# A change to a kernel

A Trainium2 kernel in raw Bass. Each change is traced through the code before it is run; then its result is given, and at the end why.

## The inputs

From the reference program:

~~~python
D_MODEL = 1024
BATCH = 1
SEQ = 512
DEPTH = 2
DEC_BATCH = 8
DEC_SEQ = 1
PAST_LEN = 4096
PAGE_SIZE = 128
CHUNK = 128
A_GROUPS = 4
D_A = D_MODEL // 2
A_GROUP_DIM = D_A // A_GROUPS
D_B = D_MODEL // 2
CONV_B_WIDTH = 3
D_C = D_MODEL // 2
CONV_C_WIDTH = 31
N_BRANCHES = 3
D_BR = D_MODEL // 2
D_IN = 2 * D_A + 3 * D_B + 2 * D_C + N_BRANCHES * D_MODEL
N_KEYS = 128
N_EXPERTS = N_KEYS * N_KEYS
PEER_HEADS = 8
PEER_TOPK = 16
D_KEY = 256
D_KEY_HALF = D_KEY // 2
PEER_BLOCK = 128
EPS = 1e-6
kernel_name = "gated_branch_chunkmlp_shortconv_conformer_peer_decode"
_drawn_inputs = setup_inputs
def setup_inputs(seed: int = 0) -> dict:
    key = jax.random.key(seed)
    ks = jax.random.split(key, 30)
    f32 = jnp.float32
    nrm = lambda k, shape, s: jax.random.normal(k, shape, f32) * s
    return {
        "x_prompt": nrm(ks[0], (BATCH, SEQ, D_MODEL), 1.0),
        "x_sample": nrm(ks[1], (DEC_BATCH, DEC_SEQ, D_MODEL), 1.0),
        "c_prompt": nrm(ks[2], (BATCH, D_MODEL), 1.0),
        "c_sample": nrm(ks[3], (DEC_BATCH, D_MODEL), 1.0),
        "state_conv_b": nrm(ks[4], (DEPTH, DEC_BATCH, CONV_B_WIDTH - 1, D_B), 0.5),
        "state_conv_c": nrm(ks[5], (DEPTH, DEC_BATCH, CONV_C_WIDTH - 1, D_C), 0.5),
        "norm_g": 1.0 + nrm(ks[6], (DEPTH, 2, D_MODEL), 0.1),
        "final_g": 1.0 + nrm(ks[7], (D_MODEL,), 0.1),
        "ada_w": nrm(ks[8], (DEPTH, D_MODEL, 6 * D_MODEL), 0.5 * D_MODEL ** -0.5),
        "ada_b": nrm(ks[9], (DEPTH, 6 * D_MODEL), 0.05),
        "w_in": nrm(ks[10], (DEPTH, D_MODEL, D_IN), D_MODEL ** -0.5),
        "ln_a_g": 1.0 + nrm(ks[11], (DEPTH, D_A), 0.1),
        "ln_a_b": nrm(ks[12], (DEPTH, D_A), 0.1),
        "w_spatial": nrm(ks[13], (DEPTH, A_GROUPS, CHUNK, CHUNK), CHUNK ** -0.5),
        "b_spatial": 1.0 + nrm(ks[14], (DEPTH, A_GROUPS, CHUNK), 0.1),
        "conv_b_w": nrm(ks[15], (DEPTH, CONV_B_WIDTH, D_B), CONV_B_WIDTH ** -0.5),
        "conv_c_w": nrm(ks[16], (DEPTH, CONV_C_WIDTH, D_C), CONV_C_WIDTH ** -0.5),
        "conv_c_b": nrm(ks[17], (DEPTH, D_C), 0.1),
        "ln_c_g": 1.0 + nrm(ks[18], (DEPTH, D_C), 0.1),
        "ln_c_b": nrm(ks[19], (DEPTH, D_C), 0.1),
        "w_branch": nrm(ks[20], (DEPTH, N_BRANCHES, D_BR, D_MODEL), D_BR ** -0.5),
        "w_out": nrm(ks[21], (DEPTH, D_MODEL, D_MODEL), D_MODEL ** -0.5),
        "peer_w_query": nrm(ks[22], (DEPTH, D_MODEL, PEER_HEADS * D_KEY), D_MODEL ** -0.5),
        "peer_sub_keys": nrm(ks[23], (DEPTH, PEER_HEADS, 2, N_KEYS, D_KEY_HALF), D_KEY_HALF ** -0.5),
        "peer_u": nrm(ks[24], (DEPTH, N_EXPERTS, D_MODEL), D_MODEL ** -0.5),
        "peer_v": nrm(ks[25], (DEPTH, N_EXPERTS, D_MODEL), PEER_HEADS ** -0.5),
    }
def setup_inputs(seed=0):
    import zlib
    import numpy as np
    out = dict(_drawn_inputs(seed))
    spreads = {}
    factors = {'b_spatial': 2.833, 'ln_c_g': 2.865, 'ln_c_b': 3.403}
    for name, (base, spread) in spreads.items():
        noise = np.random.default_rng([zlib.crc32(name.encode()), seed]).standard_normal(out[name].shape)
        drawn = base * np.exp(spread * noise) if base else spread * noise
        out[name] = __import__('jax').numpy.asarray(drawn.astype(out[name].dtype))
    for name, factor in factors.items():
        out[name] = (out[name] * factor).astype(out[name].dtype)
    return out
~~~

## The kernel

This version passes the check below. Parts that the changes do not touch are left out, as marked.

~~~python
from contextlib import ExitStack
import concourse.bass as bass
from concourse import mybir
F32 = mybir.dt.float32
F32R = mybir.dt.float32r
U32 = mybir.dt.uint32
ALU = mybir.AluOpType
ACT = mybir.ActivationFunctionType
AX_X = mybir.AxisListType.X
P = 128
D = 1024
KC = D // P
SEQ = 512
NS = 8
T = SEQ + NS
HT = T // 2
H1P = SEQ - HT
NC = 1 + NS
DEPTH = 2
BC = 4
WB, WC = 3, 31
EPS = 1e-6
NMOD = 6 * KC
HEADS, TOPK = 8, 16
HP = 2 * HEADS
NBLK = 128
ND = 392
GT = T - ND
RT_TOK, RT_N = 98, 4
# ... lines 30 to 32 left out
GB = 56
GBN = ND // GB
NSUB = ND // GS
PICKS = HEADS * TOPK
ROWS = 5
NEG = -3.0e38
T_V, T_U, T_B, T_C, T_BB, T_BR, T_O, T_Q, T_EU, T_ED = 0, 4, 8, 16, 24, 28, 64, 72, 88, 216
NT = T_ED + NBLK
RAW_PER_SLOT = NT // 4
# ... lines 42 to 57 stand in the diff
NM = M_ED + NBLK
G_BR, G_O, G_Q, G_EU, G_ED = 24, 72, 80, 96, 224
NG = G_ED // 2
G_FROM = ROUTED * PIECES
G_END = G_FROM + NSUB
# ... lines 63 to 70 left out
assert [k for b in range(NBLK) for k in adds_at(b)] == list(range(PICKS))
# ... lines 72 to 83 left out
        self.eng, self.sem, self.n = eng, sem, 0
# ... lines 85 to 97 left out
UPDATE_ORDER = (4, 5, 6, 7, 0, 1, 2, 3)
def build(nc, stream, x_t, c_t, final_g, ada_params, params, hist_b, hist_c, sub_keys,
          y_out, v_out, hb_p, hb_s, hc_p, hc_s):
    hidden_dram = nc.dram_tensor("hidden_dram", (P, NBLK, ND), F32).ap()
    gate_dram = nc.dram_tensor("gate_dram", (GBN, P, NBLK, GB), F32).ap()
    hid_tok = nc.dram_tensor("hid_tok", (P, NBLK, GT), F32).ap()
    rows_v = stream.rearrange("l n p k m -> (l n p) (k m)")
    hid_elems = hid_tok.rearrange("p j t -> (p j t)").unsqueeze(1)
    stream = stream.rearrange("l n p k m -> (l n) p k m")
    with ExitStack() as ctx:
        def sb(stack, name, shape, dt=F32):
            return stack.enter_context(nc.sbuf_tensor(name, shape, dt))
        def sem(name):
            return ctx.enter_context(nc.semaphore(name))
        raw = sb(ctx, "raw", [P, 4, KC, P])
        w_hi = sb(ctx, "w_hi", [P, 4, KC, P], F32R)
        w_lo = sb(ctx, "w_lo", [P, 4, KC, P], F32R)
        a_hi = sb(ctx, "a_hi", [P, KC * T], F32R)
        a_lo = sb(ctx, "a_lo", [P, KC * T], F32R)
        x = sb(ctx, "x", [P, KC, T])
        par = sb(ctx, "par", [P, NPAR])
        ada_par = sb(ctx, "ada_par", [P, DEPTH, NMOD + 2 * KC])
        ada_row = sb(ctx, "ada_row", [NC, 512])
        cond_silu = sb(ctx, "cond_silu", [P, KC, NC])
        mod = sb(ctx, "mod", [P, NMOD, NC])
        mod_scale = sb(ctx, "mod_scale", [P, 2, KC, NC])
        fin_g = sb(ctx, "fin_g", [P, KC])
        ident = sb(ctx, "ident", [P, P])
# ... lines 126 to 131 stand in the diff
        first = ExitStack()
        cond = sb(first, "cond", [P, KC, NC])
        iota_u = sb(first, "iota_u", [P, P], U32)
        own_row_u = sb(first, "own_row_u", [P, 1], U32)
        first.close()
# ... lines 137 to 158 left out
        ada_raw = sb(trunk, "ada_raw", [P, 2, KC, P])
# ... lines 160 to 177 left out
        acc_tok = sb(peer, "acc_tok", [P, D])
# ... lines 179 to 217 left out
        gate_buf = sb(gs, "gate_buf", [P, NBLK, GB])
# ... lines 219 to 222 left out
        hid_in01 = sb(down, "hid_in01", [P, 2, 4, ND])
        gate_in01 = sb(down, "gate_in01", [P, 2, GBN, 4 * GB])
# ... lines 225 to 229 left out
        third.close()
        peer.close()
        pg = ctx.enter_context(nc.psum_tensor("pg", [P, 2, 2, 512], F32))
        pm = ctx.enter_context(nc.psum_tensor("pm", [P, 4, 512], F32))
        raw_in = [sem(f"raw_in{s}") for s in range(4)]
# ... lines 235 to 240 stand in the diff
        passed = sem("passed")
        silu_ready = sem("silu_ready")
        ada_used, ada_row_ready, ada_prod, mod_taken = (sem(n) for n in ("ada_used", "ada_row_ready", "ada_prod", "mod_taken"))
        sq_ready, sq_used = sem("sq_ready"), sem("sq_used")
        std_ready, nb_ready, hi_of_nb, a_part = (sem(n) for n in ("std_ready", "nb_ready", "hi_of_nb", "a_part"))
# ... lines 246 to 248 left out
        v_prod, v_gelu, v_stats, v_std, v_ready = (sem(n) for n in ("v_prod", "v_gelu", "v_stats", "v_std", "v_ready"))
# ... lines 250 to 261 left out
        x_mid, x_upd, x_smp = sem("x_mid"), sem("x_upd"), sem("x_smp")
# ... lines 263 to 272 left out
        down_done, smp_prod = sem("down_done"), sem("smp_prod")
        down_in = [sem(f"down_in{b}") for b in range(3)]
        gated, ghi_ready, g_ready = sem("gated"), sem("ghi_ready"), sem("g_ready")
        y_fin, y_done = sem("y_fin"), sem("y_done")
        counts_from_one = [mod_taken, lo_ready, *pg_free, s_prod, s_copied, *hid_out, g_out, rt_ready, rt_prod]
        counts_from_two = [g_free, g_prod]
        own_act, own_dve, own_pool = sem("own_act"), sem("own_dve"), sem("own_pool")
# ... lines 280 to 286 left out
        def gated_parts(g):
            if g % 2:
                return tuple(t[:, 0:4 * ND].rearrange("p (j t) -> p j t", j=4) for t in (a_hi, a_lo))
            return h_hi0, h_lo0
        def group_in(g):
            return (hid_in2, gate_in2) if g % 3 == 2 else (hid_in01[:, g % 3], gate_in01[:, g % 3])
        def bank(d):
            return pg[:, d // 2, d % 2] if d < 4 else pm[:, d - 4]
        def samples(t):
# ... lines 296 to 303 stand in the diff
        def _(sp):
            for count in counts_from_one:
                sp.sem_inc(count, 1)
            for count in counts_from_two:
# ... lines 308 to 310 left out
            for b in range(FIRST_BATCHES):
                sp.dma_start(first_tiles[b], stream[4 * b:4 * b + 4].rearrange("n p k m -> p n k m")).then_inc(first_in[b], 16)
# ... lines 313 to 316 left out
            def load(l, r, s):
                sp.dma_start(raw[:, s], stream[bass.ds(l * (NMOD + NT) + r, 1)].rearrange("o p k m -> p (o k) m")
                             ).then_inc(raw_in[s], 16)
            for l in range(DEPTH):
                if l == 0:
                    sp.dma_start(fin_g[:, :], final_g).then_inc(fin_in, 16)
                    sp.wait_ge(ada_used, 4)
                for s in range(4):
                    if l:
                        sp.wait_ge(lo_ready, l * NT + (s - 3) + 1)
                    load(l, NMOD + s, s)
                with sp.Fori(1, (T_EU + 8) // 4) as i:
                    for s in range(4):
                        sp.wait_ge(lo_ready, l * NT + i * 4 + (s - 3) + 1)
                        load(l, i * 4 + (NMOD + s), s)
                with sp.Fori(0, NBLK // 4) as i:
                    for s in range(4):
                        sp.wait_ge(lo_ready, l * NT + i * 4 + (T_EU + 8 + s - 3) + 1)
                        load(l, i * 4 + (NMOD + T_EU + 8 + s), s)
                        sp.wait_ge(hid_ready, l * NBLK + i * 4 + (s + 1))
                        sp.dma_start(hidden_dram[:, bass.ds(i * 4 + s, 1), :].rearrange("p o t -> p (o t)"), hid[:, s, 0:ND]).then_inc(hid_out[s], 16)
                        sp.dma_start(hid_tok[:, bass.ds(i * 4 + s, 1), :].rearrange("p o t -> p (o t)"), hid[:, s, ND:T]).then_inc(hid_out[s], 16)
                with sp.Fori((T_ED + 8) // 4, NT // 4) as i:
                    for s in range(4):
                        sp.wait_ge(lo_ready, l * NT + i * 4 + (s - 3) + 1)
                        load(l, i * 4 + (NMOD + s), s)
# ... lines 343 to 347 left out
        def _(pool):
            own = Steps(pool, own_pool)
            own.do(pool.memset(ident[:, :], 0.0))
            own.do(pool.memset(ones[:, :], 1.0))
            own.do(pool.memset(eps_t[:, :], EPS))
            own.do(pool.memset(base_v[:, :], float((NMOD + T_ED) * P)))
# ... lines 354 to 356 left out
            own.do(pool.affine_select(out=ident[:, :], in_=ident[:, :], compare_op=ALU.not_equal, fill=1.0,
# ... lines 358 to 363 left out
            for l in range(DEPTH):
                if l:
                    pool.wait_ge(x_upd, l * KC)
                    pool.wait_ge(x_smp, l)
                pool.sem_inc(passed, 1)
# ... lines 369 to 374 left out
                if l == 0:
                    pool.wait_ge(ada_used, 4 * FIRST_BATCHES)
# ... lines 377 to 381 left out
                pool.sem_inc(passed, 1)
# ... lines 383 to 388 left out
                pool.sem_inc(passed, 1)
                pool.dma_start(v_out[bass.ds(l, 1)].rearrange("o s d -> (o s) d"), v_tok[P - NS:P, 4, :]).then_inc(early_out, 16)
                pool.wait_ge(cin_ready, l + 1)
                pool.sem_inc(passed, 1)
# ... lines 393 to 396 left out
                pool.sem_inc(passed, 1)
# ... lines 398 to 411 left out
                pool.sem_inc(passed, 1)
                pool.dma_start(keys[:, :, :], sub_keys[bass.ds(l, 1)].rearrange("o p h n -> p (o h) n")).then_inc(keys_in, 16)
                def gather_row(k):
                    pool.wait_ge(row_used, l * PICKS + (k + 1))
                    pool.sem_inc(passed, 1)
# ... lines 417 to 427 left out
                pool.sem_inc(passed, 1)
# ... lines 429 to 433 left out
                for s in range(4):
                    pool.wait_ge(hid_out[s], (l + 1) * (32 * NBLK // 4) + 1)
                pool.sem_inc(passed, 1)
# ... lines 437 to 442 left out
            pool.wait_ge(early_out, DEPTH * 16 * (2 + BC))
            pool.wait_ge(late_out, DEPTH * 16 * (1 + BC))
        @block.scalar
        def _(act):
# ... lines 447 to 451 left out
            def read_product(l, m, g, dst, func, **kw):
                act.wait_ge(prod, l * NM + m)
                for h in range(2):
                    own.do(act.activation(dst(h), pg[:, g % 2, h, 0:HT], func, **kw))
                own.settle()
                act.sem_inc(pg_free[g % 2], 1)
            def square(l, base, n):
                k = n if base else UPDATE_ORDER[n]
                if n >= 2:
                    act.wait_ge(sq_used, l * (2 * KC) + (base * KC + n - 1))
                if l and base == 0:
                    act.wait_ge(x_upd, (l - 1) * KC + n + 1)
                    if n == 0:
                        act.wait_ge(x_smp, l)
                act.activation(sq[:, n % 2, :], x[:, k, :], ACT.Square).then_inc(sq_ready, 1)
            def std(l, base, scale):
# ... lines 468 to 473 stand in the diff
                act.sem_inc(ada_row_ready, 1)
# ... lines 475 to 484 stand in the diff
                    ada_rows(b)
            def modulate(l, w):
                shift = 3 * KC * w
                nth = (l * 2 + w) * (KC + 1)
# ... lines 489 to 497 left out
            act.wait_ge(cond_in, 16)
            act.wait_ge(consts, 1)
            own.link(act.activation(cond_silu[:, :, :], cond[:, :, :], ACT.Silu))
            act.sem_inc(silu_ready, 1)
# ... lines 502 to 509 stand in the diff
                    for n in range(4):
                        square(l, 0, n)
                    ada_rows(2)
                    for n in range(4, KC):
                        square(l, 0, n)
                    split(l, 0, 0)
                    split(l, 0, 1)
                    ada_rows(3)
# ... lines 518 to 529 stand in the diff
                    if t < 4:
                        act.wait_ge(v_prod, l * 4 + (t + 1))
                    else:
                        act.wait_ge(prod, l * NM + 4)
                    own.link(act.activation(v_tok[:, t, :], pm[:, t % 4, :], ACT.Gelu_apprx_tanh))
# ... lines 535 to 538 left out
                own.link(act.activation(v_rstd[:, :], v_mv[:, :, 1], ACT.Sqrt, bias=eps_t[:, 0:1]))
                act.sem_inc(v_std, 1)
                for c in range(BC):
                    ada_before(l, T_U + c)
                    read_product(l, T_U + c + 1, c, lambda h, c=c: ys[:, 1, c, h * HT:(h + 1) * HT], ACT.Gelu_apprx_tanh)
                    split(l, 2, c)
                    ada_after(l, T_U + c)
                act.sem_inc(u_ready, 1)
                for c in range(BC):
# ... lines 548 to 554 left out
                    ada_after(l, n)
# ... lines 556 to 558 left out
                    ada_after(l, n + 1)
                for c in range(BC):
# ... lines 561 to 567 left out
                    if c == 0:
                        act.wait_ge(vt_prod, l + 1)
                        for g in range(BC):
                            own.do(act.copy(vs_t[:, g, :], pm[:, 0, g * P + P - NS:g * P + P]))
# ... lines 572 to 575 left out
                for c in range(BC):
# ... lines 577 to 579 left out
                    ada_after(l, T_BB + c)
# ... lines 581 to 583 left out
                for b in range(3):
                    for step in range(12):
                        n = T_BR + 12 * b + step
# ... lines 587 to 600 left out
                        ada_after(l, n)
# ... lines 602 to 612 left out
                        if b == 1 and step == 10:
                            act.wait_ge(c_sqsum, (l + 1) * BC)
                            for h in range(2):
                                own.do(act.activation(rstd[:, h * HT:(h + 1) * HT], pm[:, 2 + h, 0:HT], ACT.Sqrt,
# ... lines 617 to 623 left out
                                                      bias=p_("ln_c_b")[:, c:c + 1], scale=p_("ln_c_g")[:, c:c + 1]))
                            own.settle()
                            act.sem_inc(src_ready, 1)
                    own.restart()
                for k in range(KC):
# ... lines 629 to 634 stand in the diff
                    split(l, 0, T_O + 4 + k)
                    ada_after(l, T_O + k)
                    act.wait_ge(x_mid, l * KC + (k + 1))
# ... lines 638 to 643 stand in the diff
                    act.wait_ge(s_prod, l * HP + i * 4 + (s + 1) + 1)
                    act.wait_ge(s_used, l * (HP + 2) + i * 4 + (s + 1))
                    b = 2 * (s % 2)
                    own.do(act.copy(score[0:RT_TOK, s % 2, 0:4, :], pm[0:RT_TOK, b, :].rearrange("p (t n) -> p t n", t=4)))
                    own.do(act.copy(score[:, s % 2, 4, :], pm[:, b + 1, 0:P]))
# ... lines 649 to 667 left out
                def load_group(g):
                    hid_to, gate_to = group_in(g)
                    act.sem_inc(passed, 1)
# ... lines 671 to 673 left out
                def take_gates(n):
# ... lines 675 to 678 left out
                    for q in range(2):
                        own.do(act.copy(gate_buf[:, :, t0 + 4 * q:t0 + 4 * q + 4],
                                        pm[:, 2 * (n % 2) + q, :].rearrange("p (t j) -> p j t", t=4)))
                    own.settle()
                    act.sem_inc(g_free, 1)
                    if n % (GB // GS) == GB // GS - 1:
                        act.sem_inc(passed, 1)
                        act.dma_start(gate_dram[n // (GB // GS)].rearrange("p j t -> p (j t)"),
                                      gate_buf[:, :, :].rearrange("p j t -> p (j t)")).then_inc(g_out, 16)
                for block in range(NBLK):
                    s = block % 4
                    act.wait_ge(hid_out[s], (l * (NBLK // 4) + block // 4) * 32 + 1)
# ... lines 691 to 693 left out
                    if block < G_FROM:
# ... lines 695 to 700 left out
                        if k == PIECES - 1 and t:
                            act.wait_ge(rt_prod, l * RT_N + t + 1)
                            own.link(act.copy(rt[:, :, (t - 1) * RT_TOK:t * RT_TOK],
                                              pm[:, 0, 0:3 * RT_TOK].rearrange("p (c t) -> p c t", c=3)))
# ... lines 705 to 710 left out
                    if block == G_END + 4:
                        act.wait_ge(g_out, (l + 1) * (16 * GBN) + 1)
                        for s in range(4):
                            act.wait_ge(hid_out[s], (l * (NBLK // 4) + 2) * 32 + 1)
                        load_group(0)
                        load_group(1)
                    if block == NBLK - 5:
# ... lines 718 to 720 left out
                for block in range(NBLK - 4 if l == DEPTH - 1 else NBLK):
                    act.wait_ge(prod, l * NM + (M_ED + block + 1))
                    split_m(T_ED + 4 + block)
                    if block == 0:
                        for s in range(4):
                            act.wait_ge(hid_out[s], (l + 1) * (32 * NBLK // 4) + 1)
                        load_group(2)
# ... lines 728 to 736 stand in the diff
        @block.vector
        def _(dve):
            own = Steps(dve, own_dve)
            tt = dve.tensor_tensor
            def split(l, m, s):
                dve.wait_ge(hi_ready, l * NT + m + 1)
# ... lines 743 to 755 left out
            def norm(l, w):
# ... lines 757 to 769 left out
                own.link(tt(of_samples, of_samples, mod_scale[:, w, :, 1:NC], ALU.mult))
                own.link(tt(of_samples, of_samples, mod[:, at:at + KC, 1:NC], ALU.add))
# ... lines 772 to 780 left out
            def take_ada(b):
                layer, n = divmod(b, BATCHES)
                dve.wait_ge(ada_prod, b + 1)
                own.link(tt(mod[:, 4 * n:4 * n + 4, :], ada_bank(b)[:, 0:4 * NC].rearrange("p (m c) -> p m c", c=NC),
                            spread(ada_par[:, layer, 4 * n:4 * n + 4], NC, 4), ALU.add))
                dve.sem_inc(mod_taken, 1)
            def ada_taken(l, w):
                for b in batches_at(l, w - 2):
                    take_ada(b)
            def scale_of(l, w):
                at = KC + 3 * KC * w
                own.link(dve.tensor_scalar(mod_scale[:, w], mod[:, at:at + KC, :], 1.0, None, ALU.add))
                own.link(tt(mod_scale[:, w], mod_scale[:, w], spread(ada_par[:, l, NMOD + w * KC:NMOD + (w + 1) * KC], NC, KC), ALU.mult))
            dve.wait_ge(consts, 1)
            dve.wait_ge(ada_par_in, 16)
            for l in range(DEPTH):
                if l == 0:
                    for b in range(FIRST_BATCHES - 1):
                        take_ada(b)
                    split(l, 0, 0)
                    split(l, 1, 1)
                    take_ada(FIRST_BATCHES - 1)
                    scale_of(l, 0)
                    dve.wait_ge(x_in, 16)
# ... lines 805 to 810 stand in the diff
                    own.link(dve.bn_stats(v_stat[:, t, :], v_tok[:, t, :]))
                    own.link(dve.bn_aggr(v_mv[:, t, :], v_stat[:, t, :]))
                dve.sem_inc(v_stats, 1)
                dve.wait_ge(par_in, (l + 1) * (16 * (1 + 2 * BC)))
# ... lines 815 to 818 left out
                for c in range(BC):
                    ada_taken(l, T_U + c)
# ... lines 821 to 829 left out
                def times_factor(l, n, c, wide, narrow, w, count):
# ... lines 831 to 833 left out
                    own.do(tt(wide[:, c, w - 1:w - 1 + HT], pg[:, g, 0, 0:HT], fac[:, c % 2, 0:HT], ALU.mult))
                    own.do(tt(wide[:, c, w - 1 + HT:w - 1 + SEQ], pg[:, g, 1, 0:H1P], fac[:, c % 2, HT:SEQ], ALU.mult))
                    own.do(tt(narrow[:, c, :, w - 1], pg[:, g, 1, H1P:HT], fac[:, c % 2, SEQ:T], ALU.mult))
# ... lines 837 to 839 left out
                for c in range(BC):
# ... lines 841 to 843 left out
                    ada_taken(l, n)
                    ada_taken(l, n + 1)
# ... lines 846 to 860 left out
                def mix(l, g, first):
                    dve.wait_ge(mix_prod, l * BC + (first + 1))
                    own.link(tt(mix_t[:, :].rearrange("p (c t) -> p c t", c=4), pm[:, g, :].rearrange("p (c t) -> p c t", c=4),
# ... lines 864 to 898 left out
                for c in range(BC):
                    take(l, T_BB + c + 1)
                    ada_taken(l, T_BB + c)
                    for h in range(2):
                        s_ = slice(h * HT, (h + 1) * HT)
                        own.do(tt(ys[:, 0, c, s_], pg[:, c % 2, h, 0:HT], ys[:, 0, c, s_], ALU.mult))
# ... lines 905 to 909 left out
                def centre_c():
                    dve.wait_ge(c_sum, l + 1)
                    for h in range(2):
                        own.do(dve.tensor_scalar(mean[:, h * HT:(h + 1) * HT], pm[:, h, 0:HT], 1.0 / 512, None, ALU.mult))
# ... lines 914 to 926 left out
                for b in range(3):
                    for step in range(12):
                        n = T_BR + 12 * b + step
                        if not (step < 4 or 6 <= step < 10):
                            q = (step - 4) if step < 6 else step - 8
                            for d in (2 * q, 2 * q + 1):
# ... lines 933 to 935 left out
                                for h in range(2):
                                    s_ = slice(h * HT, (h + 1) * HT)
                                    own.do(tt(merged[:, d, s_] if b == 0 else sig[:, d % 4, s_], pg[:, m % 2, h, 0:HT],
# ... lines 939 to 946 left out
                        ada_taken(l, n)
# ... lines 948 to 969 left out
                for k in range(KC):
                    gate = mod[:, 2 * KC + k, :]
                    take(l, M_O + k + 1)
                    own.do(tt(tmp8[:, :], pg[:, k % 2, 1, H1P:HT], gate[:, 1:NC], ALU.mult))
                    for h, a, b_, ta, tb in PARTS:
                        own.do(dve.scalar_tensor_tensor(out=x[:, k, ta:tb], in0=pg[:, k % 2, h, a:b_], scalar=gate[:, 0:1],
                                                        in1=x[:, k, ta:tb], op0=ALU.mult, op1=ALU.add))
                    own.settle()
                    own.link(tt(x[:, k, SEQ:T], x[:, k, SEQ:T], tmp8[:, :], ALU.add))
                    release(k)
# ... lines 980 to 990 stand in the diff
                    dve.sem_inc(passed, 1)
                    tiles = [(t, slice(0, RT_TOK if t < RT_N else P)) for t in range(ROUTED)]
                    for t, r in tiles:
                        own.do(dve.max(pick_v[r, s, t, 0:8], score[r, s % 2, t, :]))
# ... lines 995 to 1020 left out
                dve.sem_inc(passed, 1)
                def route_piece(t, k):
# ... lines 1023 to 1064 left out
                    if k == 11:
# ... lines 1066 to 1072 left out
                        else:
                            own.link(dve.scalar_tensor_tensor(out=at_f[:, :], in0=picked[:, 0, :], scalar=float(NBLK), in1=picked[:, 1, :],
# ... lines 1075 to 1094 left out
                def gated_lo(g):
# ... lines 1096 to 1098 left out
                    dve.sem_inc(g_ready, 1)
                def add_row(k):
                    v = rows[:, k % ROWS, :]
                    dve.wait_ge(row_in[k % ROWS], row_turns(l, k) * 16)
                    if k == 0:
                        dve.tensor_scalar(acc_tok[:, :], v, coef[:, 0:1], None, ALU.mult).then_inc(row_used, 1)
                    else:
                        dve.wait_ge(row_used, l * PICKS + k + ROWS)
                        dve.scalar_tensor_tensor(out=acc_tok[:, :], in0=v, scalar=coef[:, k:k + 1], in1=acc_tok[:, :],
# ... lines 1108 to 1112 left out
                for block in range(NBLK):
# ... lines 1114 to 1118 left out
                    if block == G_FROM - 1:
# ... lines 1120 to 1122 left out
                        dve.sem_inc(passed, 1)
                        one_hots(0)
                    if block == NBLK - 5:
                        gate_times_hidden(0)
                    if block == NBLK - 2:
# ... lines 1128 to 1130 left out
                for block in range(NBLK):
                    g, j = divmod(block, 4)
                    if block + 4 < NBLK:
# ... lines 1134 to 1144 left out
                if l + 1 < DEPTH:
                    split(l + 1, 0, 0)
                    split(l + 1, 1, 1)
                    own.do(dve.tensor_scalar(base_v[:, :], base_v[:, :], float((NMOD + NT) * P), None, ALU.add))
                for n, d in enumerate(UPDATE_ORDER):
                    dve.wait_ge(down_done, l * KC + n + 1)
                    dve.scalar_tensor_tensor(out=x[:, d, 0:SEQ], in0=bank(d)[:, 0:SEQ], scalar=mod[:, 5 * KC + d, 0:1],
                                             in1=x[:, d, 0:SEQ], op0=ALU.mult, op1=ALU.add).then_inc(x_upd, 1)
                    if n == 1:
                        dve.wait_ge(smp_prod, l + 1)
                        own.link(tt(tmp64[:, :, :], pm[:, 0, 0:KC * 32].rearrange("p (d t) -> p d t", d=KC)[:, :, 32 - NS:32],
                                    mod[:, 5 * KC:6 * KC, 1:NC], ALU.mult))
# ... lines 1157 to 1160 left out
            root(2 * DEPTH)
# ... lines 1162 to 1165 left out
        def _(pe):
            def both(outs, w, a, first, last):
# ... lines 1168 to 1170 left out
                for h in range(2):
                    mm = pe.matmul(outs[h], w[1], a[h][0], start=False, stop=last)
                return mm
            def weights(l, m):
                pe.wait_ge(lo_ready, l * NT + m + 1 + 1)
# ... lines 1176 to 1179 left out
            def product(parity, s, rhs, ks=range(KC)):
                outs = [pg[:, parity, h, 0:HT] for h in range(2)]
                for n, k in enumerate(ks):
                    mm = both(outs, (w_hi[:, s, k, :], w_lo[:, s, k, :]), [rhs(n, h) for h in range(2)], n == 0, n == len(ks) - 1)
                mm.then_inc(prod, 1)
            def square_sum(l, base, k):
                pe.wait_ge(sq_ready, l * (2 * KC) + (base * KC + k + 1))
                for h in range(2):
                    mm = pe.matmul(pm[:, h, 0:HT], ones[:, :], sq[:, k % 2, h * HT:(h + 1) * HT], start=k == 0, stop=k == KC - 1)
                mm.then_inc(sq_used, 1)
            def first_ada(b):
                pe.wait_ge(first_in[b], 16)
                if b >= 2:
                    pe.wait_ge(mod_taken, b)
                for k in range(KC):
                    mm = pe.matmul(ada_bank(b)[0:NC, :], cond_silu[:, k, :], first_tiles[b][:, :, k, :], start=k == 0, stop=k == KC - 1)
# ... lines 1196 to 1206 stand in the diff
                pe.wait_ge(ada_row_ready, b + 1)
                pe.sem_inc(passed, 1)
                for s in range(4):
                    mm = pe.transpose(ada_bank(b)[:, s * NC:(s + 1) * NC], ada_row[:, s * P:(s + 1) * P], ident[0:NC, 0:NC])
                mm.then_inc(ada_prod, 1)
            def ada_step(l, w):
                for b in batches_at(l, w - 1):
                    ada_turn(b)
                for g in tiles_at(l, w):
                    ada_tile(g)
            pe.wait_ge(consts, 1)
            pe.wait_ge(silu_ready, 1)
            for l in range(DEPTH):
                if l == 0:
                    for b in range(FIRST_BATCHES):
                        first_ada(b)
                        ada_turn(b)
                        if b in (1, 2):
                            for n in range(4 * b - 4, 4 * b):
                                square_sum(l, 0, n)
                else:
                    pe.wait_ge(x_upd, (l - 1) * KC + 2)
# ... lines 1229 to 1234 stand in the diff
                    hi, lo = w_hi[:, :, k, :], w_lo[:, :, k, :]
                    out = pm[:, t % 4, :]
                    pe.matmul(out, a_hi[:, tok], hi, start=k == 0, stop=False)
                    pe.matmul(out, a_hi[:, tok], lo, start=False, stop=False)
                    return pe.matmul(out, a_lo[:, tok], hi, start=False, stop=k == KC - 1)
                weights(l, 3)
                pe.wait_ge(std_ready, l * 4 + 2)
                for k in range(KC):
                    pe.wait_ge(a_part, l * (2 * KC) + k + 1)
                    for t in range(4):
# ... lines 1245 to 1259 stand in the diff
                pe.wait_ge(v_ready, l + 1)
                pe.wait_ge(mask_done, l + 1)
                pe.wait_ge(mod_taken, l * BATCHES + (FIRST_BATCHES + 3) + 1)
                for g in range(BC):
                    mm = pe.transpose(pm[:, 0, g * P:(g + 1) * P], v_tok[:, 4, g * P:(g + 1) * P], ident[:, :])
                mm.then_inc(vt_prod, 1)
                for g in (1, 2, 3):
                    for c in range(4):
                        mm = pe.matmul(pm[:, g, c * P:(c + 1) * P], v_tok[:, c, g * P:(g + 1) * P],
                                       p_("w_s")[:, g * P:(g + 1) * P], start=True, stop=True)
                    mm.then_inc(mix_prod, 1)
# ... lines 1271 to 1276 left out
                for c in range(4):
                    mm = pe.matmul(pm[:, 0, c * P:(c + 1) * P], v_tok[:, c, 0:P], p_("w_s")[:, 0:P], start=True, stop=True)
                mm.then_inc(mix_prod, 1)
                pe.wait_ge(glu_ready, l + 1)
                for s in range(4):
# ... lines 1282 to 1284 left out
                    ada_step(l, T_BB + s)
                for b in range(3):
                    for step in range(12):
                        s = step % 4
                        weights(l, T_BR + 12 * b + step)
# ... lines 1290 to 1306 left out
                        ada_step(l, T_BR + 12 * b + step)
                        if b == 1 and step == 6:
                            pe.wait_ge(conv_ready, l + 1)
                            for c in range(BC):
                                for h in range(2):
                                    mm = pe.matmul(pm[:, h, 0:HT], ones[:, :], ys[:, 2, c, h * HT:(h + 1) * HT], start=c == 0, stop=c == BC - 1)
                            mm.then_inc(c_sum, 1)
                        if b == 1 and step == 9:
                            pe.wait_ge(mod_taken, (l + 1) * BATCHES + 1)
                            for c in range(BC):
                                pe.wait_ge(c_sq, l * BC + (c + 1))
                                for h in range(2):
                                    mm = pe.matmul(pm[:, 2 + h, 0:HT], ones[:, :], sq[:, c % 2, h * HT:(h + 1) * HT], start=c == 0, stop=c == BC - 1)
                                mm.then_inc(c_sqsum, 1)
                pe.wait_ge(merged_split, l + 1)
                for k in range(KC):
                    weights(l, T_O + k)
                    buffer(l, G_O // 2 + k // 2, k % 2)
                    product(k % 2, k % 4, chunk)
# ... lines 1326 to 1333 stand in the diff
                    pe.wait_ge(s_copied, l * HP + i * 4 + (s - 1 if s >= 1 else 0) + 1)
                    k = keys[:, bass.ds(i * 4 + s, 1), :].rearrange("p o n -> p (o n)")
                    b = 2 * (s % 2)
                    for t in range(RT_N):
                        pe.matmul(pm[0:RT_TOK, b, t * P:(t + 1) * P], q_t[:, s % 2, t * RT_TOK:(t + 1) * RT_TOK], k, start=True, stop=True)
                    pe.matmul(pm[:, b + 1, 0:P], q_t[:, s % 2, ND:T], k, start=True, stop=True).then_inc(s_prod, 1)
# ... lines 1340 to 1342 left out
                for k in range(KC):
                    pe.wait_ge(a_part, l * (2 * KC) + KC + k + 1)
                    for s in range(2):
                        mm = both([pg[:, s, h, 0:HT] for h in range(2)], (w_hi[:, s, k, :], w_lo[:, s, k, :]),
# ... lines 1347 to 1355 stand in the diff
                    product(s % 2, s, chunk)
                    scores(l, 0, s - 1)
                scores(l, 0, 3)
                with pe.Fori(1, HP // 4) as i:
                    for s in range(4):
# ... lines 1361 to 1363 left out
                        if s:
                            scores(l, i, s - 1)
                    scores(l, i, 3)
# ... lines 1367 to 1370 left out
                def gates(l, i, n):
# ... lines 1372 to 1374 left out
                    for t in range(GS):
                        for z in range(2):
                            mm = pe.matmul(pm[:, 2 * (n % 2) + t // 4, (t % 4) * P:(t % 4 + 1) * P], one_i[:, n % 2, t, :],
                                           one_j[:, n % 2, z, t, :], start=z == 0, stop=z == 1)
                    mm.then_inc(g_prod, 1)
# ... lines 1380 to 1382 left out
                with pe.Fori(0, RT_N) as i:
# ... lines 1384 to 1387 left out
                    for c in range(3):
                        mm = pe.transpose(pm[:, 0, c * RT_TOK:(c + 1) * RT_TOK], picked[0:RT_TOK, c, :], ident[0:RT_TOK, 0:RT_TOK])
                    mm.then_inc(rt_prod, 1)
                pe.wait_ge(rt_ready, (l + 1) * RT_N + 1)
                pe.sem_inc(passed, 1)
# ... lines 1393 to 1397 left out
                    up(l, 0, G_FROM + n)
                    gates(l, 0, n)
                for k in range(G_END, -(-G_END // 4) * 4):
                    up(l, 0, k)
# ... lines 1402 to 1407 stand in the diff
                        pe.wait_ge(g_ready, l * 32 + i * 2 + (b + 1))
                    hi, lo = gated_parts(b)
# ... lines 1410 to 1415 stand in the diff
                        mm = pe.matmul(out, w_lo[:, j, d, :], hi[:, j, :], start=False, stop=last)
                        if last:
                            turned_n = SEQ - ND
                            pe.transpose(bank(d)[:, ND:SEQ], acc_tok[0:turned_n, d * P:(d + 1) * P], ident[0:turned_n, 0:turned_n]
                                         ).then_inc(down_done, 1)
                    mm.then_inc(prod, 1)
# ... lines 1422 to 1424 left out
                pe.sem_inc(passed, 1)
# ... lines 1426 to 1428 left out
                with pe.Fori(1, 15) as i:
                    for b in range(2):
                        for j in range(4):
                            down_block(l, i, j, b)
# ... lines 1433 to 1442 stand in the diff
                square_sum(DEPTH, 0, n)
def _lay_out(i, np):
    L = DEPTH
    def tiles(w):
# ... lines 1447 to 1452 left out
    stream = np.empty((L, NMOD + NT, P, KC, P), np.float32)
    params = np.empty((L, P, NPAR), np.float32)
    for l in range(L):
        s = stream[l]
        s[0:NMOD] = tiles(i["ada_w"][l])
        t = s[NMOD:]
        w_in = tiles(i["w_in"][l])
        u, v, hb, bb, cb, ac, gc = (w_in[4 * n:4 * n + 4] for n in range(7))
        t[T_V:T_V + 4], t[T_U:T_U + 4] = v, u
        t[T_B:T_C:2], t[T_B + 1:T_C:2] = hb, cb
        t[T_C:T_BB:2], t[T_C + 1:T_BB:2] = gc, ac
        t[T_BB:T_BR] = bb
        for b, r in enumerate((1, 0, 2)):
            n = T_BR + 12 * b
# ... lines 1467 to 1469 left out
        t[T_O:T_Q] = tiles(i["w_out"][l])
        t[T_Q:T_EU] = tiles(i["peer_w_query"][l])
        t[T_EU:T_ED] = i["peer_u"][l].reshape(P, NBLK, KC, P).transpose(1, 3, 2, 0)
        t[T_ED:NT] = i["peer_v"][l].reshape(P, NBLK, KC, P).transpose(1, 0, 2, 3)
# ... lines 1474 to 1489 left out
    return {
        "stream": stream, "x_t": channels(tokens), "c_t": channels(cond), "final_g": channels(i["final_g"]),
# ... lines 1492 to 1496 left out
_OUTS = {
    "y_out": (P, KC, T), "v_out": (DEPTH, NS, 512), "hb_p": (DEPTH, P, BC, WB - 1), "hb_s": (DEPTH, P, BC, NS, WB - 1),
    "hc_p": (DEPTH, P, BC, WC - 1), "hc_s": (DEPTH, P, BC, NS, WC - 1),
}
def kernel(**inputs):
# ... lines 1502 to 1514 left out
    return (np.ascontiguousarray(y[:SEQ]).reshape(1, SEQ, D), np.ascontiguousarray(y[SEQ:]).reshape(NS, 1, D),
            np.asarray(r["v_out"]).reshape(DEPTH, NS, 1, 512), rows(r["hb_p"])[:, None], rows(r["hb_s"]),
            rows(r["hc_p"])[:, None], rows(r["hc_s"]))
~~~

## The check

Each version is built for the chip and then run in the instruction-level simulator with its race detector on. The run must end, and the outputs must be finite and agree with the reference within bounds. A version can fail by a data race, a semaphore race, a deadlock, NaN or inf, wrong values, a read of memory that it has not written, or a refusal by the build. The simulator fills memory that was never written with NaN and refuses most reads of bytes that still belong to an earlier tile.

## Change 1, to the kernel above

~~~diff
--- before.py
+++ after.py
@@ -42,16 +42,23 @@
 BATCHES = NMOD // 4
 FIRST_BATCHES = 2 * KC // 4
 OWN_STEPS = (3, 3, 4, 5, *range(6, 14), *range(T_BB, T_BR), *range(T_BR, T_BR + 16))
-NEXT_STEPS = tuple(range(T_BR + 24, T_O + 4))
+GAP_1, GAP_2 = T_V + 1, T_O + KC
+NEXT_STEPS = (*range(T_BR + 24, T_O + 2), GAP_2, GAP_2)
 TILE_STEP = {4 * FIRST_BATCHES + n: (0, w) for n, w in enumerate(OWN_STEPS)}
 for _l in range(1, DEPTH):
     TILE_STEP |= {4 * BATCHES * _l + n: (_l - 1, w) for n, w in enumerate(NEXT_STEPS)}
-    TILE_STEP |= {4 * BATCHES * _l + len(NEXT_STEPS) + n: (_l, w) for n, w in enumerate(OWN_STEPS)}
+    TILE_STEP |= {4 * BATCHES * _l + len(NEXT_STEPS) + n: (_l, w) for n, w in enumerate((GAP_1,) * 4 + OWN_STEPS[4:])}
 assert len(OWN_STEPS) + len(NEXT_STEPS) == NMOD and sorted(TILE_STEP) == list(range(4 * FIRST_BATCHES, NMOD * DEPTH))
+RAW_TILES = [g for g in sorted(TILE_STEP) if TILE_STEP[g][1] != GAP_1]
 def tiles_at(l, w):
     return [g for g in TILE_STEP if TILE_STEP[g] == (l, w)]
+def before(g):
+    n = RAW_TILES.index(g)
+    return RAW_TILES[n - 2] if n >= 2 else None
 def loads_at(l, w):
-    return [g for g in TILE_STEP if TILE_STEP[g][0] == l and TILE_STEP.get(g - 2) == (l, w - 1)]
+    return [g for g in RAW_TILES if TILE_STEP[g][0] == l and TILE_STEP.get(before(g)) == (l, w - 1)]
+def loads_first(l):
+    return [g for g in RAW_TILES if TILE_STEP[g][0] == l and (before(g) is None or TILE_STEP[before(g)][0] < l)]
 def batches_at(l, w):
     return [g // 4 for g in tiles_at(l, w) if g % 4 == 3]
 M_BR, M_O, M_Q, M_EU, M_ED = 28, 76, 84, 100, 228
@@ -126,6 +133,7 @@
         ones = sb(ctx, "ones", [P, P])
         iota_f = sb(ctx, "iota_f", [P, P])
         eps_t = sb(ctx, "eps_t", [P, 1])
+        root_of_one = sb(ctx, "root_of_one", [P, 1])
         own_row = sb(ctx, "own_row", [P, 1])
         base_v = sb(ctx, "base_v", [P, 1])
         tmp8 = sb(ctx, "tmp8", [P, NS])
@@ -235,6 +243,7 @@
         cond_in, x_in, fin_in, ada_par_in = sem("cond_in"), sem("x_in"), sem("fin_in"), sem("ada_par_in")
         first_in = [sem(f"first_in{b}") for b in range(FIRST_BATCHES)]
         ada_in = [sem("ada_in0"), sem("ada_in1")]
+        gap_in = sem("gap_in")
         par_in = sem("par_in")
         keys_in = sem("keys_in")
         consts = sem("consts")
@@ -296,8 +305,12 @@
             return t[:, :].rearrange("p (k t) -> p k t", k=KC)[:, :, SEQ:T]
         first_tiles = [raw[:, :, :, :], *(t[:, 0:4 * KC * P].rearrange("p (s k m) -> p s k m", s=4, k=KC) for t in (
             merged[:, :, :].rearrange("p k t -> p (k t)"), ys[:, :, :, :].rearrange("p b c t -> p (b c t)"))), last_first[:, :, :, :]]
+        gap_tiles = [t[:, 0:KC * P].rearrange("p (k m) -> p k m", k=KC) for z in range(2) for t in (
+            hid_in01[:, z].rearrange("p j t -> p (j t)"), gate_in01[:, z].rearrange("p b x -> p (b x)"))]
+        def in_gap(g):
+            return TILE_STEP.get(g, (0, 0))[1] == GAP_1
         def ada_bank(b):
-            return pm[:, 2 + b % 2]
+            return pg[:, 1, 0] if in_gap(4 * b) else pm[:, 2 + b % 2]
         PARTS = ((0, 0, HT, 0, HT), (1, 0, H1P, HT, SEQ))
         block = ctx.enter_context(nc.Block())
         @block.sync
@@ -468,6 +481,8 @@
                 act.wait_ge(sq_used, l * (2 * KC) + (base + 1) * KC)
                 for h in range(2):
                     act.activation(rstd[:, h * HT:(h + 1) * HT], pm[:, h, 0:HT], ACT.Sqrt, bias=eps_t[:, 0:1], scale=scale).then_inc(std_ready, 1)
+            def prepare_roots():
+                act.activation(root_of_one[:, 0:1], ones[:, 0:1], ACT.Sqrt)
             def ada_rows(b):
                 act.wait_ge(ada_used, 4 * (b + 1))
                 own.link(act.copy(ada_row[:, :], ada_bank(b)[0:NC, :]))
@@ -475,10 +490,14 @@
             def load_ada(g):
                 layer, n = divmod(g, NMOD)
                 act.sem_inc(passed, 1)
-                act.dma_start(ada_raw[:, g % 2], stream[layer * (NMOD + NT) + n]).then_inc(ada_in[g % 2], 16)
+                z = RAW_TILES.index(g) % 2
+                act.dma_start(ada_raw[:, z], stream[layer * (NMOD + NT) + n]).then_inc(ada_in[z], 16)
+            def load_gap(l, n):
+                act.sem_inc(passed, 1)
+                act.dma_start(gap_tiles[n], stream[l * (NMOD + NT) + 4 * FIRST_BATCHES + n]).then_inc(gap_in, 16)
             def ada_before(l, w):
                 for g in loads_at(l, w):
-                    act.wait_ge(ada_used, g - 1)
+                    act.wait_ge(ada_used, before(g) + 1)
                     load_ada(g)
             def ada_after(l, w):
                 for b in batches_at(l, w):
@@ -502,8 +521,8 @@
             own.restart()
             for l in range(DEPTH):
                 if l == 0:
-                    load_ada(4 * FIRST_BATCHES)
-                    load_ada(4 * FIRST_BATCHES + 1)
+                    for g in loads_first(0):
+                        load_ada(g)
                     ada_rows(0)
                     ada_rows(1)
                     act.wait_ge(x_in, 16)
@@ -518,12 +537,15 @@
                     split(l, 0, 2)
                     split(l, 0, 3)
                 else:
+                    prepare_roots()
                     for n in range(KC):
                         square(l, 0, n)
-                    load_ada(l * NMOD + 4 * FIRST_BATCHES)
-                    load_ada(l * NMOD + 4 * FIRST_BATCHES + 1)
                 std(l, 0, 1.0 / D)
                 modulate(l, 0)
+                ada_after(l, GAP_1)
+                if l:
+                    for g in loads_first(l):
+                        load_ada(g)
                 own.restart()
                 act.wait_ge(trunk_init, l + 1)
                 for t in range(5):
@@ -629,6 +651,7 @@
                     act.wait_ge(merged_ready, l * KC + (k + 1))
                     own.link(act.copy(a_hi[:, k * T:(k + 1) * T], merged[:, k, :]))
                     act.sem_inc(mhi_ready, 1)
+                prepare_roots()
                 for k in range(KC):
                     ada_before(l, T_O + k)
                     act.wait_ge(prod, l * NM + (M_O + k + 1))
@@ -638,6 +661,7 @@
                     square(l, 1, k)
                 std(l, 1, 1.0 / D)
                 modulate(l, 1)
+                ada_after(l, GAP_2)
                 own.restart()
                 act.wait_ge(keys_in, (l + 1) * 16)
                 def take_scores(l, i, s):
@@ -728,9 +752,14 @@
                     if block % 4 == 0 and block // 4 + 3 < NBLK // 4:
                         act.wait_ge(g_ready, l * 32 + (block // 4 + 1))
                         load_group(block // 4 + 3)
+                    if l + 1 < DEPTH and block in (NBLK - 8, NBLK - 4):
+                        act.wait_ge(g_ready, l * 32 + (block // 4 + 1))
+                        for n in range(2):
+                            load_gap(l + 1, 2 * (block == NBLK - 4) + n)
                     if block % 4 == 1 and block // 4 + 1 < NBLK // 4:
                         gated_hi(block // 4 + 1)
                 own.restart()
+            prepare_roots()
             for n in range(KC):
                 square(DEPTH, 0, n)
             std(DEPTH, 0, 1.0 / D)
@@ -805,6 +834,7 @@
                 split(l, 2, 2)
                 split(l, 3, 3)
                 norm(l, 0)
+                ada_taken(l, GAP_1 + 2)
                 own.restart()
                 for t in range(5):
                     dve.wait_ge(v_gelu, l * 5 + (t + 1))
@@ -980,11 +1010,12 @@
                     dve.sem_inc(x_mid, 1)
                     split(l, T_O + 4 + k, k % 4)
                     ada_taken(l, T_O + k)
-                    if k == KC - 2 and l + 1 < DEPTH:
-                        scale_of(l + 1, 0)
                 own.restart()
                 scale_of(l, 1)
                 norm(l, 1)
+                ada_taken(l, GAP_2 + 2)
+                if l + 1 < DEPTH:
+                    scale_of(l + 1, 0)
                 own.restart()
                 def tops_of(l, i, s):
                     dve.wait_ge(s_copied, l * HP + i * 4 + (s + 1) + 1)
@@ -1196,11 +1227,17 @@
                 mm.then_inc(ada_used, 4)
             def ada_tile(g):
                 b, s = divmod(g, 4)
-                pe.wait_ge(ada_in[g % 2], (g // 2 - 2 * FIRST_BATCHES + 1) * 16)
+                if in_gap(g):
+                    pe.wait_ge(gap_in, g // NMOD * 64)
+                    tile = gap_tiles[s]
+                else:
+                    z, turns = RAW_TILES.index(g) % 2, RAW_TILES.index(g) // 2
+                    pe.wait_ge(ada_in[z], (turns + 1) * 16)
+                    tile = ada_raw[:, z]
                 if s == 0:
                     pe.wait_ge(mod_taken, b)
                 for k in range(KC):
-                    mm = pe.matmul(ada_bank(b)[0:NC, s * P:(s + 1) * P], cond_silu[:, k, :], ada_raw[:, g % 2, k, :],
+                    mm = pe.matmul(ada_bank(b)[0:NC, s * P:(s + 1) * P], cond_silu[:, k, :], tile[:, k, :],
                                    start=k == 0, stop=k == KC - 1)
                 mm.then_inc(ada_used, 1)
             def ada_turn(b):
@@ -1229,6 +1266,7 @@
                     pe.wait_ge(x_smp, l)
                     for n in range(KC):
                         square_sum(l, 0, n)
+                    ada_step(l, GAP_1)
                 def v_parts(t, k):
                     t0 = t * P if t < 4 else T - P
                     tok = slice(k * T + t0, k * T + t0 + P)
@@ -1245,15 +1283,19 @@
                         mm = v_parts(t, k)
                         if k == KC - 1:
                             mm.then_inc(v_prod, 1)
+                ada_step(l, GAP_1 + 1)
                 pe.wait_ge(v_gelu, l * 5 + 1)
                 for k in range(KC):
                     mm = v_parts(4, k)
                 mm.then_inc(prod, 4)
                 pe.wait_ge(v_gelu, l * 5 + 4)
                 pe.sem_inc(passed, 1)
-                ada_step(l, 3)
+                if l == 0:
+                    ada_step(l, T_V + 3)
                 for w in range(T_U, T_C):
                     weights(l, w)
+                    if w == T_U + 1:
+                        pe.wait_ge(mod_taken, l * BATCHES + FIRST_BATCHES + (2 if l else 1))
                     buffer(l, w // 2 - 2, w % 2)
                     product(w % 2, w % 4, chunk)
                     ada_step(l, w)
@@ -1326,8 +1368,13 @@
                     ada_step(l, T_O + k)
                     if k >= 2:
                         square_sum(l, 1, k - 2)
-                for k in range(KC - 2, KC):
-                    square_sum(l, 1, k)
+                square_sum(l, 1, KC - 2)
+                gap = tiles_at(l, GAP_2)
+                for g in gap[0:1]:
+                    ada_tile(g)
+                square_sum(l, 1, KC - 1)
+                for g in gap[1:]:
+                    ada_tile(g)
                 def scores(l, i, s):
                     pe.wait_ge(keys_in, (l + 1) * 16)
                     pe.wait_ge(q_ready, l * HP + i * 4 + (s + 1))
@@ -1347,9 +1394,10 @@
                                   [chunk(k, h) for h in range(2)], k == 0, k == KC - 1)
                         if k == KC - 1:
                             mm.then_inc(prod, 1)
+                ada_step(l, GAP_2 + 1)
+                scores(l, 0, 0)
                 if l + 1 < DEPTH:
                     pe.wait_ge(mod_taken, (l + 1) * BATCHES + FIRST_BATCHES + 1)
-                scores(l, 0, 0)
                 for s in range(2, 4):
                     weights(l, T_Q + s)
                     buffer(l, G_Q // 2 + 1, s % 2)
@@ -1402,6 +1450,11 @@
                 with pe.Fori(-(-G_END // 4), NBLK // 4) as i:
                     for k in range(4):
                         up(l, i, k)
+                def turn_samples(l):
+                    pe.wait_ge(x_upd, l * KC + 1)
+                    for d in range(KC):
+                        mm = pe.transpose(pm[:, 0, d * 32:(d + 1) * 32], acc_tok[P - 32:P, d * P:(d + 1) * P], ident[P - 32:P, P - 32:P])
+                    mm.then_inc(smp_prod, 1)
                 def down_block(l, i, j, b, first=False, last=False):
                     weights(l, i * 8 + (T_ED + 4 * b + j))
                     if j == 0:
@@ -1410,6 +1463,8 @@
                     if last:
                         pe.wait_ge(row_used, (l + 1) * PICKS + ROWS)
                     for d in UPDATE_ORDER:
+                        if last and d == UPDATE_ORDER[4]:
+                            turn_samples(l)
                         out = bank(d)[:, 0:ND]
                         pe.matmul(out, w_hi[:, j, d, :], hi[:, j, :], start=first, stop=False)
                         pe.matmul(out, w_hi[:, j, d, :], lo[:, j, :], start=False, stop=False)
@@ -1433,10 +1488,6 @@
                 for b in range(2):
                     for j in range(4):
                         down_block(l, 15, j, b, last=b == 1 and j == 3)
-                pe.wait_ge(x_upd, l * KC + 1)
-                for d in range(KC):
-                    mm = pe.transpose(pm[:, 0, d * 32:(d + 1) * 32], acc_tok[P - 32:P, d * P:(d + 1) * P], ident[P - 32:P, P - 32:P])
-                mm.then_inc(smp_prod, 1)
             pe.wait_ge(x_upd, (DEPTH - 1) * KC + 2)
             pe.wait_ge(x_smp, DEPTH)
             for n in range(KC):
~~~

### Trace

1. The diff, hunk by hunk.
- Tables: GAP_1 = 1 and GAP_2 = 72 appear; ada tiles 62, 63 and 64..67 move; `RAW_TILES`, `before`, `loads_at` and `loads_first` change.
- `root_of_one` [P,1] and semaphore `gap_in` are new.
- `gap_tiles` are views of `hid_in01` and `gate_in01`; batch 16 uses bank `pg[:, 1, 0]`.
- ACT: `prepare_roots`, `load_ada`, `load_gap`, `ada_before`, `loads_first`, and two `ada_after` calls. Gap loads come at down blocks 120 and 124.
- DVE: two `ada_taken` calls; `scale_of(l + 1, 0)` moves later.
- PE: `ada_tile` chooses its source; GAP_1 and GAP_2 steps are added; a wait is added at T_U+1; the `mod_taken` wait follows `scores(l, 0, 0)`; `turn_samples` moves into the last down block.

2. Tables by hand. OWN_STEPS has 4+8+4+16 = 32 entries; NEXT_STEPS has 14+2 = 16; the sum is NMOD = 48. Layer 0 holds g = 16..47. Then 48..61 sit at (0, 52..65), 62 and 63 at (0, 72), 64..67 at (1, 1), and 68..95 at (1, 6..43). The assertion on 16..95 holds. RAW_TILES skips 64..67, so index(63) = 47 and index(68) = 48, and `before(68)` = 62.

3. Are all raw loads issued once, into a free slot? First trip: `loads_first(0)` = [16, 17]. Tile 18 has before = 16 at w = 3, so it loads at w = 4 under `ada_used >= 17`, which tile 16 produces. Tile 62 (before 60, w = 64) loads at 65, and tile 63 at 66, both inside the T_O loop. `loads_first(1)` = [68, 69] follows `ada_after(1, GAP_1)`, whose `ada_rows(16)` waits for `ada_used` 68, so tiles 62 and 63 are long consumed. Tile 68 waits for (24+1)*16 on `ada_in[0]`; 24 earlier loads used that slot. The counts agree. In the last trip, tile 95 waits on slot 1 for (37+1)*16, with 38 odd-index loads.

4. Batch 15 (tiles 60..63, bank `pm[:, 3]`). Tiles 60 and 61 run at steps 64 and 65, then 62 before `square_sum(l, 1, KC - 1)`, and 63 after it. Square sums use `pm[:, 0]` and `pm[:, 1]`, so the open accumulation is in other banks. Each tile starts and finishes its own group. `ada_turn(15)` comes from `ada_step(l, GAP_2 + 1)`, the copy from `ada_after(l, GAP_2)`, the take from `ada_taken(l, GAP_2 + 2)`: each finds batch 15 exactly once.

5. Can step 4 deadlock? PE issues tile 63 before the query products. ACT finishes `modulate(l, 1)` first, then waits for `ada_used` 64. PE does products 0 and 1 from `a_part`, which needs only modulate and norm, then waits for `ada_row_ready` 16. DVE finishes norm before it waits for `ada_prod` 16. No cycle.

6. Does `scores(l, 0, 0)` ahead of the `mod_taken` wait collide with batch 15? With s = 0, b = 0, so it writes `pm` 0 and 1. Score s = 1 writes `pm` 2 and 3, after `mod_taken >= 12+4+1 = 17`. `mod_taken` counts from one, so 17 means batches 0..15 taken.

7. `scale_of(1, 0)` reads `mod[8..15]`, batches 14 and 15. Batch 14 is taken at T_O+1 and 15 just before the call. Closed by DVE order with `own.link`.

8. Batch 16 in layer 1. PE writes `pg[:, 1, 0]`, bank(2), after eight square sums. Is bank 2 still being read by the update? ACT's square n waits for `x_upd` n+1; `square_sum` 7 therefore implies all eight updates, including d = 2 at n = 6. Closed. ACT copies after 68, PE transposes after `ada_row_ready` 17, DVE reads after `ada_prod` 17. The next writer is the parity-1 product at w = 5, behind `mod_taken >= 12+4+2 = 18`, meaning batches 0..16. Product w = 4 uses parity 0. ACT and PE may be active together, but in different banks, as the Trainium skill's bank rule asks.

9. Deadlock around GAP_1? PE does tiles 64..67, then the v parts for t = 0..3, then `ada_turn(16)`. The v parts need ACT modulate and DVE norm; ACT's `ada_rows(16)` and DVE's take come after those. DVE then waits only for PE, which needs neither `v_stats` nor later splits. It advances. `ada_row` is overwritten only after `ada_used` 4(b+1), later in PE order than batch b−1's transposes; the Trainium skill states that matmuls complete in program order.

10. Gap loads. `hid_in01[:, z]` holds 4*392 = 1568 elements and `gate_in01[:, z]` 7*224 = 1568; each tile needs 1024. Slot 0 is overwritten at block 120 after `g_ready >= 31`, that is group 30 (30 % 3 = 0); slot 1 at block 124 after 32, group 31. This matches the condition under which `load_group` recycles a slot. `gated_hi(31)` is issued at block 121, so the wait at 124 does not block its own producer. Four DMAs give 64, and the PE wait is `64 // 48 * 64` = 64, the full total; no partial count is read. Source row is layer 1, 16+n, which is tile 64+n.

11. Do other tensors share the bytes of `hid_in01` with layer 1's early writes? Pool starts layer 1 writes after `x_upd` 8 and `x_smp`, not after `ada_used` 68. The stack placement and those Pool lines are left out, so this stays an open risk. The raw loads to `ada_raw`, in `trunk`, do follow `ada_used` 68.

12. `turn_samples`. In the last block, after d = 4, 5, 6, 7, PE waits for `x_upd >= l*8+1`, the update of d = 4 from `pm[:, 0]`. Is DVE able to get there? It needs `split(l+1, 0, 0)` and `split(l+1, 1, 1)`, whose high parts ACT makes after down products 124 and 125, not 127. `down_done` 1 is already signalled. DVE does n = 0 and 1, then waits for `smp_prod`, which PE now supplies. The transposes overwrite only the drained `pm[:, 0]`; `acc_tok` is complete through the `row_used` wait. Layer 1's square sums still wait for `x_smp`.

13. `prepare_roots` reads `ones` after `consts`, writes a never-read column, and only ACT writes it. Calls are separated by many ACT self-waits on a FIFO queue. Growth is 4 bytes per partition before padding.

14. Forecast: every printed chain closes. The riskiest new access is the GAP_1 read of tiles parked in `hid_in01` and `gate_in01` across the layer edge. Its loads close on `g_ready` 31 and 32 and its read on `gap_in` 64; the unseen overlap in step 11 keeps a data race possible. A pass is the likelier result.

Verdict before the run: it passes the check (chance of passing: 70 in 100).

### Result

The version passed the check. It also gave the right result on a Trainium2 chip.

## Why change 1 passed

A near version failed with a data race:

~~~text
PsumBankConflict: PSUM bank conflict (core 0): Activation READ(pm) and the earlier PE WRITE(pm) both use PSUM bank 6, partitions 0-31, and nothing orders them: the earlier instruction is PE instruction #168 and engine Activation is only synchronized with PE instructions through #157.
Prior Instruction I-16209 :  PE Matmult out=[dt.float32@pm_set+1024:[[2048, 9], [1, 128]]] in=[dt.float32@ada_raw_set+896:[[2048, 128], [1, 128]], dt.float32@cond_silu_set+63:[[72, 128], [1, 9]]] start_tensor_calc=False stop_tensor_calc=True tile_size=(128, 32) tile_position=(0, 0)  update:S[ada_used]++1
[cut]
~~~

From that version to this one:

~~~diff
--- before.py
+++ after.py
@@ -43,5 +43,5 @@
 FIRST_BATCHES = 2 * KC // 4
 OWN_STEPS = (3, 3, 4, 5, *range(6, 14), *range(T_BB, T_BR), *range(T_BR, T_BR + 16))
-GAP_1, GAP_2 = T_V + 2, T_O + KC
+GAP_1, GAP_2 = T_V + 1, T_O + KC
 NEXT_STEPS = (*range(T_BR + 24, T_O + 2), GAP_2, GAP_2)
 TILE_STEP = {4 * FIRST_BATCHES + n: (0, w) for n, w in enumerate(OWN_STEPS)}
@@ -542,9 +542,9 @@
                         square(l, 0, n)
                 std(l, 0, 1.0 / D)
+                modulate(l, 0)
+                ada_after(l, GAP_1)
                 if l:
                     for g in loads_first(l):
                         load_ada(g)
-                modulate(l, 0)
-                ada_after(l, GAP_1)
                 own.restart()
                 act.wait_ge(trunk_init, l + 1)
~~~

The easiest break is step numbering in layer 0. `ada_step(l, GAP_1 + 1)`, placed after the v products for t = 0..3, runs in both layers. With `GAP_1` = 1 it asks layer 0 for steps 1 and 2, which hold no batch and no tile. Tiles 16 and 17 sit at step 3 and are issued only by `ada_step(l, T_V + 3)`, after `pe.wait_ge(v_gelu, l * 5 + 4)`, when ACT has read all four v banks.

In the near version `GAP_1` was T_V + 2, so the same call was `ada_step(0, 3)` and wrote tile 16 before that wait. Batch 4 uses `pm[:, 2]`, the bank from which ACT takes v tile t = 2. The message fits: output offset 1024 is `pm[:, 2]`, and `ada_raw` offset 896 is slot 0, k = 7. ACT had waited for `v_prod` 3, the end of t = 2 (#157). Three matmuls for t = 3 and eight for tile 16 end at #168.

The deciding rule, from the Trainium skill's PSUM page and the message, is that two engines may not touch one bank and quadrant unordered.

In layer 1, tiles 64..67 go to `pg[:, 1, 0]`, after all eight updates and ahead of the parity-1 product, which waits for `mod_taken` 18.

The trace in hindsight. The forecast was right. Step 8 decided the layer 1 half: eight updates before bank 2 is written, and 18 for batches 0..16. Steps 8 and 9 never ran `ada_step(l, GAP_1 + 1)` in layer 0, where the value 1 keeps the call empty and the value 2 does not; that is the risk the near version met. Step 11 rested on left-out stack and Pool lines; the simulator reported no race there, and the chip run gave the right result.

To carry over. When a step constant picks work from a table, evaluate every unguarded call that uses it, plus its offsets, in every layer, and check that a step number meant for one layer is empty in the others.
